# A change to a kernel

A Trainium2 kernel in raw Bass. Each change is traced through the code before it is run; then its result is given, and at the end why.

## The inputs

From the reference program:

~~~python
D_MODEL = 1024
BATCH = 1
SEQ = 512
DEPTH = 2
N_MIXERS = 2
N_GDN_LAYERS = (DEPTH + 1) // 2
N_DIFF_LAYERS = DEPTH // 2
GDN_HEADS = 8
GDN_DK = 128
GDN_DV = 128
GDN_QK = GDN_HEADS * GDN_DK
GDN_V = GDN_HEADS * GDN_DV
GDN_CONV = 4
GDN_CHUNK = 64
GDN_IN = 2 * GDN_QK + 2 * GDN_V + 2 * GDN_HEADS
DIFF_HEADS = 8
DIFF_HD = D_MODEL // (2 * DIFF_HEADS)
DIFF_IN = 3 * D_MODEL
DIFF_Q_BLOCK = 128
ROPE_THETA = 10000.0
FFN_HIDDEN = 2816
FFN_CONV = 3
DEEPNORM_ALPHA = (2.0 * DEPTH) ** 0.25
DEEPNORM_BETA = (8.0 * DEPTH) ** -0.25
LN_EPS = 1e-5
RMS_EPS = 1e-6
kernel_name = "hybrid_gdn_diffattn_convffn_deepnorm"
_drawn_inputs = setup_inputs
def setup_inputs(seed: int = 0) -> dict:
    key = jax.random.key(seed)
    ks = jax.random.split(key, 24)
    f32 = jnp.float32
    nrm = lambda k, shape, s: jax.random.normal(k, shape, f32) * s
    x = jax.random.normal(ks[0], (BATCH, SEQ, D_MODEL), f32)
    offset = jax.random.randint(ks[1], (BATCH, 1), 0, 4096, dtype=jnp.int32)
    positions = offset + jnp.arange(SEQ, dtype=jnp.int32)[None, :]
    ng, nd = N_GDN_LAYERS, N_DIFF_LAYERS
    conv_ch = 2 * GDN_QK + GDN_V
    dt = jnp.exp(jax.random.uniform(ks[2], (ng, GDN_HEADS), f32, math.log(1e-3), math.log(1e-1)))
    return {
        "x": x,
        "positions": positions,
        "gdn_w_in": nrm(ks[3], (ng, D_MODEL, GDN_IN), D_MODEL ** -0.5),
        "gdn_conv_w": nrm(ks[4], (ng, GDN_CONV, conv_ch), GDN_CONV ** -0.5),
        "gdn_a_log": jnp.log(jax.random.uniform(ks[5], (ng, GDN_HEADS), f32, 1.0, 16.0)),
        "gdn_dt_bias": dt + jnp.log(-jnp.expm1(-dt)),
        "gdn_norm_w": 1.0 + nrm(ks[6], (ng, GDN_DV), 0.02),
        "gdn_w_out": nrm(ks[7], (ng, GDN_V, D_MODEL), GDN_V ** -0.5 * DEEPNORM_BETA),
        "diff_w_in": nrm(ks[8], (nd, D_MODEL, DIFF_IN), D_MODEL ** -0.5),
        "diff_lam_q1": nrm(ks[9], (nd, DIFF_HD), 0.1),
        "diff_lam_k1": nrm(ks[10], (nd, DIFF_HD), 0.1),
        "diff_lam_q2": nrm(ks[11], (nd, DIFF_HD), 0.1),
        "diff_lam_k2": nrm(ks[12], (nd, DIFF_HD), 0.1),
        "diff_subln_w": 1.0 + nrm(ks[13], (nd, 2 * DIFF_HD), 0.02),
        "diff_w_out": nrm(ks[14], (nd, D_MODEL, D_MODEL), D_MODEL ** -0.5 * DEEPNORM_BETA),
        "ffn_w_up": nrm(ks[15], (DEPTH, D_MODEL, 2 * FFN_HIDDEN), D_MODEL ** -0.5),
        "ffn_conv_w": nrm(ks[16], (DEPTH, FFN_CONV, 2 * FFN_HIDDEN), FFN_CONV ** -0.5),
        "ffn_conv_b": nrm(ks[17], (DEPTH, 2 * FFN_HIDDEN), 0.01),
        "ffn_w_down": nrm(ks[18], (DEPTH, FFN_HIDDEN, D_MODEL), FFN_HIDDEN ** -0.5 * DEEPNORM_BETA),
        "ln_mix_g": 1.0 + nrm(ks[19], (DEPTH, D_MODEL), 0.02),
        "ln_mix_b": nrm(ks[20], (DEPTH, D_MODEL), 0.01),
        "ln_ffn_g": 1.0 + nrm(ks[21], (DEPTH, D_MODEL), 0.02),
        "ln_ffn_b": nrm(ks[22], (DEPTH, D_MODEL), 0.01),
    }
def setup_inputs(seed=0):
    import zlib
    import numpy as np
    out = dict(_drawn_inputs(seed))
    spreads = {}
    factors = {'gdn_norm_w': 24.165,
     'diff_lam_q1': 34.724,
     'diff_lam_k1': 50.096,
     'diff_lam_k2': 33.04,
     'diff_subln_w': 24.876,
     'ffn_conv_b': 8.0,
     'ln_mix_b': 3.1,
     'ln_ffn_b': 3.054,
     'diff_lam_q2': 8.0}
    for name, (base, spread) in spreads.items():
        noise = np.random.default_rng([zlib.crc32(name.encode()), seed]).standard_normal(out[name].shape)
        drawn = base * np.exp(spread * noise) if base else spread * noise
        out[name] = __import__('jax').numpy.asarray(drawn.astype(out[name].dtype))
    for name, factor in factors.items():
        out[name] = (out[name] * factor).astype(out[name].dtype)
    return out
~~~

## The kernel

This version passes the check below. Parts that the changes do not touch are left out, as marked.

~~~python
from contextlib import ExitStack
import itertools
import math
import numpy as np
import concourse.bass as bass
from concourse import mybir
F32 = mybir.dt.float32
F32R = mybir.dt.float32r
BF16 = mybir.dt.bfloat16
I32 = mybir.dt.int32
ALU = mybir.AluOpType
ACT = mybir.ActivationFunctionType
AX = mybir.AxisListType
ds = bass.ds
P = 128
T = 512
NT = T // P
D = 1024
KT = D // P
# ... lines 20 to 22 left out
FFN = 2816
JT = FFN // P
# ... lines 25 to 32 left out
SLOT = 1024
RAW = 2
WS = 4
# ... lines 36 to 44 left out
            (8, 0, 1, 3), (9, 1, 0, 0), (9, 1, 1, 0), (10, 1, 0, 1), (10, 1, 1, 1), (11, 1, 0, 2), (11, 1, 1, 2),
            (12, 1, 0, 3), (12, 1, 1, 3), (13, 0, 0, 4), (13, 0, 1, 4), (14, 1, 0, 4), (14, 1, 1, 4), (15, 0, 0, 5),
            (15, 0, 1, 5), (15, 1, 0, 5), (15, 1, 1, 5)]
HELD = WS
OUT_BANKS = [[(0, 1), (2, 3), (4, 6), (5, 7)], [(0, 1), (2, 3), (4, 5), (6, 7)], [(0, 1), (4, 5), (6, 7), (2, 3)],
# ... lines 50 to 56 stand in the diff
C_DOWN = [C_UP[0] + 2 * JT, 0]
C_V = C_DOWN[0] + JT
C_QK = C_V + KT
C_ATT_OUT = C_QK + 2 * HEADS
C_UP[1] = C_ATT_OUT + HEADS
C_DOWN[1] = C_UP[1] + 2 * JT
CHUNKS = C_DOWN[1] + JT
T_GDN_IN = 0
T_UP = [T_GDN_IN + 4 * HEADS, 0]
T_QK = T_UP[0] + 2 * JT
T_UP[1] = T_QK + 2 * HEADS
BOTH = (0, 1)
def numbered(keys):
    return {k: i + 1 for i, k in enumerate(keys)}, len(keys)
def levels(first=(), then=(), inside=()):
    keys = []
    for s in LEVELS:
        keys += [f"P{s}", *(first if s == LEVELS[0] else [f"{k}{s}" for k in inside])]
# ... lines 75 to 81 left out
O_AT, O_N = numbered(["o1", "og", "hi", "lo"])
# ... lines 83 to 86 left out
IA, IA_N = numbered(["q tap", "q silu", "q sq", "q hi", "k tap", "k silu", "k sq", "k hi", "q ln", "q exp", "k ln",
                     "k exp"])
ID, ID_N = numbered(["q1", "q2", "q lo", "k1", "k2", "k lo", "q norm", "k norm"])
# ... lines 90 to 101 left out
def build(nc, a):
    ctx = ExitStack()
    with ctx:
# ... lines 105 to 109 left out
        x_hi = sb("x_hi", [P, KT, T], F32R)
        x_lo = sb("x_lo", [P, KT, T], F32R)
        y_at = nc.sbuf_base
        sb("scratch", [P, KT, T])
        raw = sb("raw", [P, RAW, SLOT])
        w_hi = sb("w_hi", [P, WS, SLOT], F32R)
        w_lo = sb("w_lo", [P, WS, SLOT], F32R)
        u_hi = sb("u_hi", [P, JT, T], F32R)
        u_lo = sb("u_lo", [P, JT, T], F32R)
# ... lines 119 to 125 left out
        after = sb("after", [P, P])
# ... lines 127 to 156 left out
        uh_at = y_at + (KT * T + RAW * SLOT + 2 * SLOT * WS) * 4
        ul_at = uh_at + JT * T * 4
        free_at = {"y": y_at, "uh0": uh_at, "ul0": ul_at, "uh": uh_at + HEADS * T * 4, "ul": ul_at + HEADS * T * 4}
        def place(region, slot, name, shape, dt=F32):
            return nc.alloc_sbuf_tensor_at(name, shape, dt, offset=free_at[region] + slot * slot_bytes)
        rows = place("uh", 0, "rows", [P, 5, P])
        w_ab = place("uh", 2, "w_ab", [P, KT, 2 * HEADS])
        wab_hi = place("uh0", 0, "wab_hi", [P, KT, P], F32R)
        wab_lo = place("uh0", 2, "wab_lo", [P, KT, P], F32R)
        abT = place("uh0", 4, "abT", [P, T])
        from_mid = place("uh0", 5, "from_mid", [P, P])
        gcol_t = place("uh0", 7, "gcol_t", [P, P])
        ang, turns = place("y", 4, "ang", [P, T]), place("y", 5, "turns", [P, T])
        pos_i = place("y", 6, "pos_i", [P, T], I32)
        lamp = place("y", 7, "lamp", [P, 2, HD])
        acc_a = place("y", 0, "acc_a", [P, 2, T])
        acc_b = place("y", 2, "acc_b", [P, 2, T])
        qT, kT, vT, gT = ([place("y", 4 * e + i, f"{n}T{e}", [P, T]) for e in BOTH] for i, n in enumerate("qkvg"))
        sq_q = place("uh", 13, "sq_q", [P, T])
        sq_k = place("ul", 13, "sq_k", [P, T])
# ... lines 177 to 179 left out
        def pair(name, slot, shape=(P, NT, P)):
            return [place("uh", slot, f"{name}0", list(shape)), place("ul", slot, f"{name}1", list(shape))]
        PB, ROW, KD, ER, DT, DD, LT, TM, TT, RW, RV, QD = (pair(n, i) for i, n in enumerate(
# ... lines 183 to 185 left out
        v_tok = place("y", 0, "v_tok", [P, NT, D])
        qk_raw = [place("uh", i, f"qk_raw{i}", [P, T]) for i in range(2)]
        rope1 = [place("uh", 2 + i, f"rope1{i}", [P, T]) for i in range(2)]
        rope2 = [place("uh", 4 + i, f"rope2{i}", [P, T]) for i in range(2)]
        qr = place("uh", 6, "qr", [P, T])
        kr = place("uh", 8, "kr", [P, T])
        vh = place("uh", 9, "vh", [P, NT, P])
        Eb = [[place("ul", 2 * i + c, f"Eb{i}{c}", [P, T]) for c in range(2)] for i in range(2)]
        Pm = [place("ul", 4 + i, f"Pm{i}", [P, T]) for i in range(2)]
        PTs = [place("ul", 6 + i, f"PTs{i}", [P, T]) for i in range(2)]
        att_sq = place("ul", 8, "att_sq", [P, T])
        att_rms = place("ul", 9, "att_rms", [P, 2, NT])
        att_o = place("ul", 10, "att_o", [P, T])
        att_col = place("ul", 11, "att_col", [P, 2, 3, 2])
        gdn_hi = [place("uh", 4 * i, f"gdn_hi{i}", [P, SLOT], F32R) for i in range(3)] + [place("y", 0, "gdn_hi3", [P, SLOT], F32R)]
        gdn_lo = [place("uh", 4 * i + 2, f"gdn_lo{i}", [P, SLOT], F32R) for i in range(3)] + [
            place("y", 2, "gdn_lo3", [P, SLOT], F32R)]
        att_hi = [place("y", 0, "att_hi0", [P, SLOT], F32R), place("y", 4, "att_hi1", [P, SLOT], F32R),
# ... lines 204 to 213 stand in the diff
                    return hi[c - base - WS], lo[c - base - WS]
            return w_hi[:, c % WS, :], w_lo[:, c % WS, :]
        bank = [ctx.enter_context(nc.psum_tensor(f"bank{i}", [P, T], F32)) for i in range(8)]
        def X(e, i):
            return bank[2 + 3 * e + i]
        raw_loaded = [sem(f"raw_loaded{i}") for i in range(RAW)]
        hi_ready, lo_ready, chunk_done = sem("hi_ready"), sem("lo_ready"), sem("chunk_done")
# ... lines 221 to 240 left out
        tb_done, ln_act, ln_dve, ln_pool = sem("tb_done"), sem("ln_act"), sem("ln_dve"), sem("ln_pool")
        f_act, f_dve = sem("f_act"), sem("f_dve")
        v_psum, v_out = sem("v_psum"), sem("v_out")
# ... lines 244 to 251 left out
        def wait_done(eng, stage, tb, half):
            kind, count = DONE[stage, tb, half]
            eng.wait_ge(tb_done if kind == "half" else chunk_done, count)
        def fcw(l, j, t):
            return vec[:, l, ds(j * 2 * JT + t, 1)] if j < 2 else vec[:, 2, ds(l * 2 * JT + t, 1)]
        def fcb(l, t):
            return vec[:, 3, ds(l * 2 * JT + t, 1)]
# ... lines 259 to 267 left out
        rows_dram = nc.dram_tensor("decay_rows", (HEADS, T), F32, kind="Internal").ap()
# ... lines 269 to 271 left out
            return w[:, ds(col, P)].rearrange("(k p) n -> p k n", p=P)
        def split_hi(act, base, it, r):
            s = (base + r) % WS
            act.wait_ge(raw_loaded[(base + r) % RAW], 16 * ((base + r) // RAW + WS // RAW * it + 1))
# ... lines 276 to 281 stand in the diff
            nc.vector.tensor_tensor(w_lo[:, s, :], raw[:, (base + r) % RAW, :], w_hi[:, s, :].bitcast(F32),
                                    ALU.subtract).then_inc(lo_ready, 1)
        def hold_hi(act, c, free):
            act.wait_ge(raw_loaded[c % RAW], 16 * (c // RAW + 1))
            act.wait_ge(*free)
            nc.scalar.activation(chunk_at(c)[0][:, :], raw[:, c % RAW, :], ACT.Copy).then_inc(hi_ready, 1)
        def hold_lo(dve, c):
            dve.wait_ge(hi_ready, c + 1)
            hi, lo = chunk_at(c)
            nc.vector.tensor_tensor(lo[:, :], raw[:, c % RAW, :], hi[:, :].bitcast(F32),
                                    ALU.subtract).then_inc(lo_ready, 1)
# ... lines 293 to 300 left out
        def _(sp):
            def load(base, it, r, src, first=False):
                if not first:
                    sp.wait_ge(lo_ready, base + WS * it + r - RAW + 1)
                nk, nn = src.shape[1], src.shape[2]
                dst = raw[:, (base + r) % RAW, 0:nk * nn].rearrange("p (k n) -> p k n", k=nk)
                sp.dma_start(dst, src).then_inc(raw_loaded[(base + r) % RAW], 16)
            def load_gdn(it, r, first=False):
                tile = ORDER[r % 4] * HEADS + r // 4
                load(C_GDN_IN, 2 * it, r, tile_of(w_gdn, (2 * it + tile) * P), first)
            def load_rows(c, w, k, n=D, col=0):
                load(c, 0, 0, w[k * P:(k + 1) * P, col:col + n].rearrange("(k p) n -> p k n", p=P))
            def load_up(l):
                with sp.Fori(0, JT // 2) as it:
                    for r in range(4):
                        load(C_UP[l], it, r, tile_of(a["ffn_w_up"][l], (r % 2) * FFN + (2 * it + r // 2) * P))
            def load_down(l):
                for k in range(JT):
                    load_rows(C_DOWN[l] + k, a["ffn_w_down"][l], k)
# ... lines 320 to 323 left out
            load_gdn(0, 0, first=True)
# ... lines 325 to 329 left out
            load_gdn(0, 1, first=True)
# ... lines 331 to 377 left out
            for i, v in enumerate(("diff_lam_q1", "diff_lam_k1", "diff_lam_q2", "diff_lam_k2")):
                param(lamv[:, i, :], a[v][0].partition_broadcast(P), lam_loaded)
            load_down(0)
            for k in range(KT):
                load_rows(C_V + k, w_att, k, D, 2 * D)
            with sp.Fori(0, PAIRS) as it:
                for r in range(4):
                    load(C_QK, it, r, tile_of(w_att, (r % 2) * D + (2 * it + r // 2) * P))
# ... lines 386 to 391 left out
            for tb in range(NT):
                rows_out = a["out"][0, tb * P:(tb + 1) * P, :]
                if tb < POOL_TB[3]:
# ... lines 395 to 406 left out
        def _(pool):
# ... lines 408 to 438 left out
            for i, s in enumerate(LEVELS):
# ... lines 440 to 456 left out
            with pool.Fori(0, PAIRS) as it:
                for e in BOTH:
# ... lines 459 to 467 left out
            def affine(i):
                for tb in range(POOL_TB[i]):
                    y = x_tok[:, tb, :]
                    if tb == 0:
                        pool.wait_ge(gb_loaded, 32 * (i + 1))
                    pool.wait_ge(ln_dve, LN[i, "n", tb])
                    nc.gpsimd.tensor_tensor(y, y, gb[:, 0, :], ALU.mult).then_inc(ln_pool, 1)
                    pool.wait_ge(ln_pool, LP[i, "g", tb])
# ... lines 476 to 482 stand in the diff
                nc.gpsimd.tensor_tensor(rope1[kind][:, :], qk_raw[kind][:, :], cos[:, :],
                                        ALU.mult).then_inc(rope_pool, 1)
            def take_v(g):
# ... lines 486 to 491 stand in the diff
                    rope_cos(h + 1, kind)
                pool.wait_ge(t_pe, 1 + TP_N * h + TP["pv"])
                take_v(h + 1)
            affine(3)
        @block.scalar
        def _(act):
            def hi(j, tb):
                for half in range(2):
                    act.wait_ge(turned, stage_x(j, tb, half))
                    nc.scalar.activation(tokens(x_hi, tb, half), turned_bank(j, tb, half), ACT.Copy).then_inc(x_hi_ready, 1)
            act.wait_ge(eps_ready, 1)
            nc.scalar.activation(small[:, 9:10], eps[:, 1:2], ACT.Copy)
            hi(0, 0)
            hi(0, 1)
            split_hi(act, 0, 0, 0)
            hi(0, 2)
            hi(0, 3)
            act.wait_ge(wab_loaded, 16)
            act.wait_ge(wab_zero, 2)
            nc.scalar.activation(wab_hi[:, :, 0:2 * HEADS], w_ab[:, :, :], ACT.Copy).then_inc(wab_act, 1)
            split_hi(act, 0, 0, 1)
# ... lines 513 to 515 left out
            split_hi(act, C_GDN_IN, 0, 2)
            def gate(h, e):
                act.wait_ge(chunk_done, 4 * h + 1)
                nc.scalar.activation(gT[e][:, :], bank[0][:, :], ACT.Silu).then_inc(bank_read[0], 1)
            act.wait_ge(ab_psum, 1)
            nc.scalar.activation(abT[0:2 * HEADS, :], bank[2][0:2 * HEADS, :], ACT.Copy).then_inc(abT_act, 1)
            split_hi(act, C_GDN_IN, 0, 3)
            act.wait_ge(masks_ready, N_MASKS)
            nc.scalar.activation(ones_r[:, :], ones[:, :], ACT.Copy)
# ... lines 525 to 538 left out
            nc.scalar.activation(gcol_t[0:NT * HEADS, :], bank[2][0:NT * HEADS, 192:192 + P], ACT.Copy).then_inc(ab_act, 1)
            gate(0, 0)
            act.wait_ge(taps_ready, 1)
            def tap(h, r):
                act.wait_ge(chunk_done, 4 * h + r + 1)
                act.wait_ge(in_act, 1 + IA_N * h + (IA["q silu"] if r == 3 else 0))
                if r == 1 and not (isinstance(h, int) and h == 0):
                    act.wait_ge(in_v_act, VA_N * h)
                nc.scalar.activation(scr[:, r % 2, :], bank[r % 2][:, :], ACT.Copy,
# ... lines 548 to 555 left out
            def square_hi(h, i):
                if i == 0:
                    if not (isinstance(h, int) and h == 0):
# ... lines 559 to 562 left out
                nc.scalar.activation(sq_hi[:, :], sq_qk[i][:, :], ACT.Copy).then_inc(in_act, 1)
# ... lines 564 to 587 left out
            def step(h, e, more):
# ... lines 589 to 592 left out
                def copied(s):
                    pe("tt" if s == LEVELS[0] else f"tt{s}")
                    nc.scalar.activation(TT[e][:, :, :], v3(X(e, 1 if s == LEVELS[0] else 2)), ACT.Copy).then_inc(d_act, 1)
                def values(n):
                    pe(f"v{n}")
                    nc.scalar.activation(S_V[e][:, 1, :], X(e, 1)[:, n * P:(n + 1) * P], ACT.Copy).then_inc(d_act, 1)
                if not more:
                    split_hi(act, C_GDN_IN, h, 7)
                silu(h, e, 3)
                pe("lt")
                nc.scalar.activation(LT[e][:, :, :], v3(X(e, 0)), ACT.Copy).then_inc(d_act, 1)
                if more:
                    split_hi(act, C_GDN_IN, h, 7)
                    gate(h + 1, 1 - e)
                    differences(h + 1, 1 - e)
                else:
                    hold_hi(act, C_GDN_OUT + WS, (d_dve, D_DVE0 + h * DVE_N))
                copied(LEVELS[0])
                if more:
                    split_hi(act, C_GDN_IN, h, 8)
                    tap(h + 1, 1)
                copied(LEVELS[1])
                if not more:
                    hold_hi(act, C_GDN_OUT + WS + 1, (o_dve, O_N * h))
# ... lines 617 to 620 left out
                else:
                    hold_hi(act, C_GDN_OUT + WS + 2, (o_dve, O_N * h))
                copied(LEVELS[3])
                if more:
                    square_hi(h + 1, 0)
                    tap(h + 1, 2)
                    split_hi(act, C_GDN_IN, h, 9)
                else:
                    hold_hi(act, C_GDN_OUT + WS + 3, (o_dve, O_N * h))
# ... lines 630 to 632 left out
                nc.scalar.activation(WN[e][:, :, :], v3(X(e, 0)), ACT.Copy, scale=-1.0).then_inc(d_act, 1)
# ... lines 634 to 641 left out
                if more:
                    split_hi(act, C_GDN_IN, h, 10)
# ... lines 644 to 667 left out
            split_hi(act, C_GDN_IN, 0, 4)
# ... lines 669 to 683 left out
            split_hi(act, C_GDN_IN, 0, 5)
            split_hi(act, C_GDN_IN, 0, 6)
# ... lines 686 to 697 left out
            def split(c):
                split_hi(act, c, 0, 0)
            def mixer_out(l):
# ... lines 701 to 706 left out
                hi(j, 0)
                hi(j, 1)
# ... lines 709 to 712 left out
                hi(j, 2)
                hi(j, 3)
            def split_up(l, r):
                c = C_UP[l] + r
                act.wait_ge(raw_loaded[c % RAW], 16 * (c // RAW + 1))
                act.wait_ge(chunk_done, c - HEADS + 1)
                nc.scalar.activation(w_hi[:, c % WS, :], raw[:, c % RAW, :], ACT.Copy).then_inc(hi_ready, 1)
            def down(l):
                i, j, b = 2 * l + 1, 2 * l + 2, C_DOWN[l]
                for k in range(2, JT):
                    split(b + k)
                    if l == 0 and k in (6, 9):
                        t, count = (sin, 10) if k == 6 else (cos, 18)
                        act.wait_ge(rope_dve, count)
                        nc.scalar.activation(t[:, :], t[:, :], ACT.Sin).then_inc(rope_act, 1)
# ... lines 728 to 750 stand in the diff
                        b = bank[UP_BANKS[l][r]] if isinstance(it, int) else bank[r % 2]
                        s, gate = r // 2, r % 2 == 0
                        p = JT * l + 2 * it + s
                        if not isinstance(it, int) or r >= 2:
                            split_hi(act, C_UP[l], it, r + 2)
                        acc = (acc_a if gate else acc_b)[:, s, :]
                        t = 2 * it + s + (0 if gate else JT)
                        act.wait_ge(chunk_done, C_UP[l] + 4 * it + r + 1)
# ... lines 759 to 763 left out
                        else:
                            act.wait_ge(f_dve, 1 + 4 * p + 3)
                            nc.scalar.activation(u_hi[:, ds(2 * it + s, 1), :].rearrange("p a t -> p (a t)"), acc,
                                                 ACT.Copy).then_inc(f_act, 1)
                tiles(0)
                with act.Fori(1, JT // 2) as it:
                    tiles(it)
# ... lines 771 to 786 stand in the diff
                                     scale=(HD ** -0.5 if kind == 0 else 1.0)).then_inc(bank_read[kind], 1)
            def step(it, r):
                h = 2 * it + r
                more = not (isinstance(h, int) and h == HEADS - 1)
# ... lines 791 to 797 left out
                def turned_p(qb):
                    W = (qb + 1) * P
                    act.wait_ge(t_pe, 1 + h * TP_N + TP["turn", qb])
                    nc.scalar.activation(PTs[qb % 2][:, 0:W], bank[2][:, 0:W], ACT.Copy).then_inc(t_act, 1)
                exps(0)
                if not (isinstance(h, int) and h == 0):
# ... lines 804 to 806 left out
                split_hi(act, C_QK, it, 2 * r + 4)
                if not more:
                    split_hi(act, C_QK, it, 2 * r + 5)
# ... lines 810 to 813 left out
                else:
                    hold_hi(act, C_ATT_OUT + 4, (v_head, HEADS))
                exps(3)
                turned_p(2)
                if more:
                    split_hi(act, C_QK, it, 2 * r + 5)
                else:
                    hold_hi(act, C_ATT_OUT + 5, (v_head, HEADS))
                turned_p(3)
                if not more:
                    hold_hi(act, C_ATT_OUT + 6, (rope_head, R_DVE0 + RD_N * h + RD["kr"]))
                    hold_hi(act, C_ATT_OUT + 7, (rope_head, R_DVE0 + RD_N * h + RD["kr"]))
# ... lines 826 to 829 left out
                act.wait_ge(n_dve, ND_N * h + ND["ms"])
                nc.scalar.activation(att_rms[:, 1, :], att_rms[:, 0, :], ACT.Sqrt, bias=bias_rms_small,
                                     scale=SMALL * SMALL).then_inc(n_act, 1)
            def out_hi(h):
# ... lines 834 to 843 stand in the diff
                    step(it, r)
            step(0, HEADS - 1)
            out_hi(HEADS - 1)
            mixer_out(1)
# ... lines 848 to 850 left out
        def _(dve):
# ... lines 852 to 854 left out
            for i, s in enumerate([*bank_read, in_act, in_dve, d_pe, d_dve, d_act, d_pool, f_act, f_dve,
# ... lines 856 to 859 left out
            def lo(j, tb):
                for half in range(2):
                    dve.wait_ge(x_hi_ready, stage_x(j, tb, half))
                    nc.vector.tensor_tensor(tokens(x_lo, tb, half), turned_bank(j, tb, half),
                                            tokens(x_hi, tb, half).bitcast(F32), ALU.subtract).then_inc(x_split, 1)
            lo(0, 0)
            lo(0, 1)
            split_lo(dve, 0, 0, 0)
            lo(0, 2)
            lo(0, 3)
# ... lines 870 to 872 left out
            split_lo(dve, 0, 0, 1)
            split_lo(dve, 0, 0, 2)
# ... lines 875 to 919 left out
            def square_lo(h, i):
                dve.wait_ge(in_act, 1 + IA_N * h + IA["qk"[i] + " hi"])
# ... lines 922 to 940 left out
            def out_lo(h, e):
# ... lines 942 to 944 left out
                dve.wait_ge(o_dve, O_N * h + O_AT["hi"])
# ... lines 946 to 965 left out
            def step(h, e, more, first=False):
# ... lines 967 to 1007 left out
                if not first:
                    normed(h - 1, 1 - e)
                if not more:
                    split_lo(dve, C_GDN_IN, h, 7)
# ... lines 1012 to 1033 left out
                if more:
                    tap(h + 1, 1, 0)
                    if not first:
                        out_hi(h - 1, 1 - e)
                added(1)
                if more:
                    tap(h + 1, 1, 1)
                    if not first:
                        out_lo(h - 1, 1 - e)
                else:
                    hold_lo(dve, C_GDN_OUT + 5)
# ... lines 1045 to 1049 left out
                else:
                    hold_lo(dve, C_GDN_OUT + 6)
                added(2)
                if more:
                    split_lo(dve, C_GDN_IN, h, 8)
# ... lines 1055 to 1061 left out
                else:
                    hold_lo(dve, C_GDN_OUT + 7)
                for n in range(NT - 1):
                    pe(f"S{n}")
                    S, new = S_V[e][:, 0, :], X(e, 0)[:, n * P:(n + 1) * P]
                    if n == 0:
                        nc.vector.tensor_copy(S, new).then_inc(d_dve, 1)
                        if more:
                            split_lo(dve, C_GDN_IN, h, 9)
# ... lines 1071 to 1077 left out
                if more:
                    split_lo(dve, C_GDN_IN, h, 10)
# ... lines 1080 to 1089 left out
            split_lo(dve, C_GDN_IN, 0, 3)
# ... lines 1091 to 1093 left out
            split_lo(dve, C_GDN_IN, 0, 4)
# ... lines 1095 to 1105 left out
            split_lo(dve, C_GDN_IN, 0, 5)
            split_lo(dve, C_GDN_IN, 0, 6)
            dve.wait_ge(place_ready, 1)
            dve.wait_ge(masks_ready, N_MASKS)
            step(0, 0, True, first=True)
# ... lines 1111 to 1116 left out
            def stats(i, tb):
                def own(*key):
                    dve.wait_ge(ln_dve, LN[i, *key])
                for half in range(2):
                    wait_done(dve, ST_OUT[i], tb, half)
                    z = x_tok[:, tb, half * T:(half + 1) * T]
                    psum = bank[OUT_BANKS[i][tb][half]][:, :]
                    nc.vector.scalar_tensor_tensor(z, z, ALPHA, psum, ALU.mult,
                                                   ALU.add).then_inc(ln_dve, 1)
                for half in range(2):
                    own("z", tb, half)
                    nc.vector.bn_stats(bn[:, tb, half, :], x_tok[:, tb, half * T:(half + 1) * T]).then_inc(ln_dve, 1)
                own("bn", tb, 1)
                nc.vector.bn_aggr(mv[:, tb, :], bn[:, tb, :, :].rearrange("p a b -> p (a b)")).then_inc(ln_dve, 1)
                own("mv", tb)
            def scaled(i, tb):
                y, mean, rstd = x_tok[:, tb, :], mv[:, tb, 0:1], std[:, tb:tb + 1]
                if tb >= POOL_TB[i]:
                    if tb == POOL_TB[i]:
# ... lines 1136 to 1140 left out
                if tb < POOL_TB[i]:
# ... lines 1142 to 1147 left out
            def split(c):
                split_lo(dve, c, 0, 0)
            def mixer_out(l):
                i, j = 2 * l, 2 * l + 1
                stats(i, 0)
                stats(i, 1)
                scaled(i, 0)
                scaled(i, 1)
                split(C_UP[l])
                lo(j, 0)
                split(C_UP[l] + 1)
                lo(j, 1)
                stats(i, 2)
                split(C_UP[l] + 2)
                stats(i, 3)
                split(C_UP[l] + 3)
                scaled(i, 2)
                scaled(i, 3)
                lo(j, 2)
                lo(j, 3)
            def table(t, shift, k):
# ... lines 1169 to 1173 left out
                for i, part in enumerate(two_pi_parts()):
# ... lines 1175 to 1201 left out
            def down(l):
                i, j, b = 2 * l + 1, 2 * l + 2, C_DOWN[l]
                for k in range(2, JT):
                    split(b + k)
# ... lines 1206 to 1211 left out
                        lambda_sums()
                    if l == 0 and k == 12:
                        lambda_rest()
                if l == 0:
                    hold_lo(dve, C_V)
# ... lines 1217 to 1237 stand in the diff
                        b = bank[UP_BANKS[l][r]] if isinstance(it, int) else bank[r % 2]
                        s, gate = r // 2, r % 2 == 0
                        p = JT * l + 2 * it + s
                        if not isinstance(it, int) or r >= 2:
                            split_lo(dve, C_UP[l], it, r + 2)
                        acc = (acc_a if gate else acc_b)[:, s, :]
                        t = 2 * it + s + (0 if gate else JT)
# ... lines 1245 to 1258 left out
                                                    u_hi[:, slot, :].rearrange("p a t -> p (a t)").bitcast(F32),
                                                    ALU.subtract).then_inc(f_dve, 1)
                tiles(0)
                with dve.Fori(1, JT // 2) as it:
                    tiles(it)
# ... lines 1264 to 1272 stand in the diff
                name = "qk"[kind]
                last = R_DVE0 + RD_N * g
                dve.wait_ge(rot_pe, 2 * g + kind + 1)
                nc.vector.tensor_tensor(rope2[kind][:, :], bank[4 + kind][:, :], sin[:, :], ALU.mult).then_inc(rope_head, 1)
                dve.wait_ge(rope_head, last + RD["rope2 " + name])
                dve.wait_ge(rope_pool, 2 * g + kind + 1)
                dst = (qr, kr)[kind]
                nc.vector.tensor_tensor(dst[:, :], rope1[kind][:, :], rope2[kind][:, :], ALU.add).then_inc(rope_head, 1)
# ... lines 1281 to 1294 left out
            def out_lo(h):
                slot = ds(h, 1)
                dve.wait_ge(n_act, NA_N * h + NA["hi"])
# ... lines 1298 to 1300 left out
            def step(it, r):
                h = 2 * it + r
                first = isinstance(h, int) and h == 0
                more = not (isinstance(h, int) and h == HEADS - 1)
# ... lines 1305 to 1323 left out
                if not first:
                    row_factor(h - 1)
                maxima(0)
                if not first:
# ... lines 1328 to 1330 left out
                if not first:
# ... lines 1332 to 1334 left out
                split_lo(dve, C_QK, it, 2 * r + 4)
                if not more:
                    split_lo(dve, C_QK, it, 2 * r + 5)
                maxima(3)
                mix(2)
                if not more:
                    hold_lo(dve, C_ATT_OUT + 4)
                mix(3)
                if more:
                    split_lo(dve, C_QK, it, 2 * r + 5)
                    rope(h + 1, 0)
                else:
                    hold_lo(dve, C_ATT_OUT + 5)
# ... lines 1348 to 1350 left out
                if not more:
                    hold_lo(dve, C_ATT_OUT + 6)
# ... lines 1353 to 1356 left out
            split_lo(dve, C_QK, 0, 3)
# ... lines 1358 to 1365 left out
            hold_lo(dve, C_ATT_OUT + 7)
# ... lines 1367 to 1370 left out
        def _(pe):
# ... lines 1372 to 1382 left out
            def tile(base, it, it_tile, r, t):
                pe.wait_ge(lo_ready, base + WS * it + r + 1)
                pe.wait_ge(bank_read[t % 2], it_tile + 1)
                s = (base + r) % WS
                for k in range(KT):
                    block_products(t % 2, s, k, k == KT - 1)
            def unit(i, tb, k, c, K, hi, lo, held, done, which=BOTH):
                pe.wait_ge(lo_ready, c + 1)
                tok, (high, low) = slice(tb * P, (tb + 1) * P), chunk_at(c)
                for half in which:
                    out, cols = bank[OUT_BANKS[i][tb][half]][:, :], slice(half * T, (half + 1) * T)
                    nc.tensor.matmul(out, hi[:, k, tok], high[:, cols], start=(k == 0), stop=False)
                    nc.tensor.matmul(out, hi[:, k, tok], low[:, cols], start=False, stop=False)
                    ins = nc.tensor.matmul(out, lo[:, k, tok], high[:, cols], start=False, stop=(k == K - 1))
                    if held and half == 1:
                        ins.then_inc(chunk_done, 1)
                    elif done:
                        ins.then_inc(tb_done, 1)
            def block_products(b, s, k, last, cols=slice(0, T)):
                hi, lo = (w[:, s, k * P:(k + 1) * P] for w in (w_hi, w_lo))
                out = bank[b][:, cols]
                nc.tensor.matmul(out, hi, x_hi[:, k, cols], start=(k == 0), stop=False)
                nc.tensor.matmul(out, hi, x_lo[:, k, cols], start=False, stop=False)
                ins = nc.tensor.matmul(out, lo, x_hi[:, k, cols], start=False, stop=last)
                if last and cols.stop == T:
                    ins.then_inc(chunk_done, 1)
            def project(h, q0, q1):
                for q in range(q0, q1):
                    r, k, i = q // (3 * KT), q // 3 % KT, q % 3
# ... lines 1412 to 1414 left out
                    w, x = ((w_hi, x_hi), (w_hi, x_lo), (w_lo, x_hi))[i]
                    last = (k, i) == (KT - 1, 2)
                    ins = nc.tensor.matmul(bank[r % 2][:, :], w[:, r, k * P:(k + 1) * P], x[:, k, :],
                                           start=(k, i) == (0, 0), stop=last)
                    if last:
                        ins.then_inc(chunk_done, 1)
            def square_sum(h, e, i):
                pe.wait_ge(in_act, 1 + IA_N * h + IA["qk"[i] + " hi"])
                nc.tensor.matmul(X(e, i)[:, :], ones_r[:, :], sq_hi[:, :], start=True, stop=False)
                pe.wait_ge(in_dve, 1 + ID_N * h + ID["qk"[i] + " lo"])
                nc.tensor.matmul(X(e, i)[:, :], ones_r[:, :], sq_lo[:, :], start=False,
                                 stop=True).then_inc(in_sums, 1)
            def mixer_unit(l, tb, k, which=BOTH):
                unit(2 * l, tb, k, (C_GDN_OUT, C_ATT_OUT)[l] + k, HEADS, u_hi, u_lo, tb == NT - 1, k == HEADS - 1, which)
            def step(h, e, more):
# ... lines 1430 to 1466 left out
                def at(t):
# ... lines 1468 to 1478 left out
                four(0, at(LM), None, turn=True)
# ... lines 1480 to 1486 left out
                four(0, at(LT), at(TM))
                dve("A")
                four(1, at(TM), None, turn=True)
# ... lines 1490 to 1500 left out
                four(0, at(LT), at(TM))
                four(2, at(TM), None, turn=True)
# ... lines 1503 to 1508 left out
                four(0, at(LT), at(TM))
                four(2, at(TM), None, turn=True)
# ... lines 1511 to 1516 left out
                four(0, at(LT), at(TM))
                four(2, at(TM), None, turn=True)
# ... lines 1519 to 1528 left out
                for n in range(NT):
# ... lines 1530 to 1538 left out
                    if n == 0:
                        four(0, at(RW), at(TT))
# ... lines 1541 to 1554 left out
                assert done[0] == 12 * KT
# ... lines 1556 to 1562 left out
            for k in range(KT):
                block_products(0, 0, k, k == KT - 1, early)
            pe.wait_ge(wab_dve, 1)
            pe.wait_ge(x_split, stage_x(0, 3, 1))
            for k in range(KT):
                nc.tensor.matmul(bank[2][:, :], wab_hi[:, k, :], x_hi[:, k, :], start=(k == 0), stop=False)
                nc.tensor.matmul(bank[2][:, :], wab_hi[:, k, :], x_lo[:, k, :], start=False, stop=False)
                ins = nc.tensor.matmul(bank[2][:, :], wab_lo[:, k, :], x_hi[:, k, :], start=False, stop=(k == KT - 1))
            ins.then_inc(ab_psum, 1)
            for k in range(KT // 2):
# ... lines 1573 to 1581 left out
            for k in range(KT // 2, KT):
                block_products(0, 0, k, k == KT - 1, late)
            project(0, 3 * KT, 3 * KT + 6)
# ... lines 1585 to 1591 left out
            project(0, 3 * KT + 6, 3 * KT + 12)
# ... lines 1593 to 1595 left out
            project(0, 3 * KT + 12, 9 * KT)
# ... lines 1597 to 1602 left out
            project(0, 9 * KT, 12 * KT)
            pe.wait_ge(vec_ready, 4)
            square_sum(0, 0, 1)
            with pe.Fori(0, PAIRS - 1) as it:
                for e in BOTH:
# ... lines 1608 to 1610 left out
            def up_tile(l, r, cols):
# ... lines 1612 to 1614 left out
                for k in range(KT):
                    if k % 4 == 0:
                        pe.wait_ge(x_split, stage_x(2 * l + 1, (cols.stop - 1) // P, k // 4))
                    block_products(UP_BANKS[l][r], (C_UP[l] + r) % WS, k, k == KT - 1, cols)
            def turn_out(i, tb):
                if tb < POOL_TB[i]:
                    pe.wait_ge(ln_pool, LP[i, "b", tb])
                else:
                    pe.wait_ge(ln_dve, LN[i, "y", tb, 1])
                turn(i + 1, tb)
            def ffn_start(l):
# ... lines 1626 to 1629 left out
                turn_out(2 * l, 2)
                up_tile(l, 3, early)
                turn_out(2 * l, 3)
                for r in range(4):
                    up_tile(l, r, late)
            def ffn(l):
                for r in range(4, 8):
                    tile(C_UP[l], 0, T_UP[l] // 2 + (1 if r < 6 else 3), r, r)
                with pe.Fori(1, JT // 2 - 1) as it:
                    for r in range(4, 8):
                        tile(C_UP[l], it, T_UP[l] // 2 + 2 * it + r // 2, r, r)
            def down_unit(l, tb, k, last_block=NT - 1):
                unit(2 * l + 1, tb, k, C_DOWN[l] + k, JT, u_hi, u_lo, tb == last_block, k == JT - 1)
            def down(l):
                pe.wait_ge(f_dve, 1 + 4 * (JT * l + 1))
                for tb in (1, 2, 3):
                    down_unit(l, tb, 0, 0)
                pe.wait_ge(bank_read[0], T_UP[l] // 2 + JT + 1)
                pe.wait_ge(bank_read[1], T_UP[l] // 2 + JT + 1)
                down_unit(l, 0, 0, 0)
                for k in range(1, JT - HELD):
                    pe.wait_ge(f_dve, 1 + 4 * (JT * l + k + 1))
                    for tb in range(NT):
                        down_unit(l, tb, k)
                for tb in range(NT):
# ... lines 1655 to 1662 stand in the diff
                    mixer_unit(l, 2, k)
                for k in range(HEADS):
                    if k in (3, 5):
                        turn_out(2 * l, k // 4)
                    mixer_unit(l, NT - 1, k)
# ... lines 1668 to 1673 left out
            for tb in BOTH:
                mixer_unit(0, tb, HEADS - 1)
            mixer_rest(0)
            ffn_start(0)
            ffn(0)
            down(0)
            def v_unit(tb, k):
# ... lines 1681 to 1700 stand in the diff
                    if k == 0:
                        pe.wait_ge(lo_ready, C_QK + 2 * g + kind + 1)
                        pe.wait_ge(bank_read[kind], T_QK // 2 + g + 1)
                    block_products(kind, (C_QK + 2 * odd + kind) % WS, k, k == KT - 1)
            def rotate(g, kind):
                wait_read(pe, kind, T_QK // 2 + g)
                nc.tensor.matmul(bank[4 + kind][:, :], swap[:, :], qk_raw[kind][:, :], start=True,
                                 stop=True).then_inc(rot_pe, 1)
# ... lines 1709 to 1714 left out
            def step(it, r):
                h = 2 * it + r
                last = isinstance(h, int) and h == HEADS - 1
# ... lines 1718 to 1750 left out
                def values(qb):
                    act("PT", qb)
                    for kb_ in range(qb + 1):
                        ins = nc.tensor.matmul(bank[3][:, qb * P:(qb + 1) * P], PTs[qb % 2][:, kb_ * P:(kb_ + 1) * P],
                                               vh[:, kb_, :], start=(kb_ == 0), stop=(kb_ == qb))
                    if qb == NT - 1:
# ... lines 1757 to 1763 stand in the diff
                scores(1)
                fill(3, 4)
                if not first:
                    turned_out(h - 1)
                fill(4, 5)
                turn(0)
                scores(2)
                pe.wait_ge(v_head, h + 1)
                if not first:
                    pe.wait_ge(n_dve, ND_N * (h - 1) + ND["lo"])
# ... lines 1774 to 1782 left out
                if not last:
                    rotate(h + 1, 0)
                turn(3)
                fill(13, 15)
                values(3)
                fill(15, 16)
# ... lines 1789 to 1796 stand in the diff
                    step(it, r)
            step(0, HEADS - 1)
            pe.wait_ge(t_act, 1 + (HEADS - 1) * TA_N + TA["exp", 3, 1])
            mixer_unit(1, 2, 0)
# ... lines 1801 to 1804 left out
            for k in (HEADS - 2, HEADS - 1):
                pe.wait_ge(n_dve, ND_N * (k + 1))
                for tb in BOTH:
# ... lines 1808 to 1822 left out
ND, ND_N = numbered(["oc", "ms", "inv", "flag", "o", "lo"])
NA, NA_N = numbered(["sq", "std", "hi"])
# ... lines 1825 to 1830 left out
def finished():
    last = [C_GDN_OUT + HEADS - 1, C_DOWN[0] + JT - 1, C_V + KT - 1, C_ATT_OUT + HEADS - 1, C_DOWN[1] + JT - 1]
    at, n = {}, 0
    for stage, tb, half in itertools.product(range(5), range(NT), range(2)):
        if half == 1 and tb == NT - 1:
            at[stage, tb, half] = "chunk", last[stage] + 1
# ... lines 1837 to 1845 stand in the diff
              for tb in range(NT)]
    if i % 2 == 0:
        parts = [stats[0], stats[1], affine[0], affine[1], stats[2], stats[3], affine[2], affine[3]]
    else:
        parts = [p for tb in range(NT) for p in (stats[tb], affine[tb])]
    return [(i, *key) for part in parts for key in part]
LN, _ = numbered([key for i in range(2 * DEPTH) for key in norm_steps(i)])
LN_START = list(itertools.accumulate([0] + [len(norm_steps(i)) for i in range(2 * DEPTH)]))
LP, _ = numbered([(i, key, tb) for i in range(2 * DEPTH) for tb in range(POOL_TB[i]) for key in ("g", "b")])
LP_START = list(itertools.accumulate([0] + [2 * n for n in POOL_TB]))
# ... lines 1856 to 1860 left out
def kernel(**inputs):
# ... lines 1862 to 1867 left out
    aps = {n: nc.dram_tensor(f"in_{n}", v.shape, mybir.dt.from_np(v.dtype), kind="ExternalInput").ap()
           for n, v in arrays.items()}
    aps["out"] = nc.dram_tensor("out_x", (1, T, D), F32, kind="ExternalOutput").ap()
# ... lines 1871 to 1873 left out
~~~

## The check

Each version is built for the chip and then run in the instruction-level simulator with its race detector on. The run must end, and the outputs must be finite and agree with the reference within bounds. A version can fail by a data race, a semaphore race, a deadlock, NaN or inf, wrong values, a read of memory that it has not written, or a refusal by the build. The simulator fills memory that was never written with NaN and refuses most reads of bytes that still belong to an earlier tile.

## Change 1, to the kernel above

~~~diff
--- before.py
+++ after.py
@@ -50,7 +50,7 @@
              [(0, 1), (2, 3), (4, 5), (6, 7)]]
 TURN_BANKS = [OUT_BANKS[1], OUT_BANKS[0], OUT_BANKS[1], OUT_BANKS[2]]
 UP_BANKS = [(0, 1, 2, 3), (0, 1, 4, 5)]
-POOL_TB = [0, 2, 0, 2]
+POOL_TB = [0, 1, 0, 2]
 C_GDN_IN = 0
 C_GDN_OUT = C_GDN_IN + 4 * HEADS
 C_UP = [C_GDN_OUT + HEADS, 0]
@@ -204,10 +204,11 @@
                   place("uh", 0, "att_hi2", [P, SLOT], F32R), place("uh", 4, "att_hi3", [P, SLOT], F32R)]
         att_lo = [place("y", 2, "att_lo0", [P, SLOT], F32R), place("y", 6, "att_lo1", [P, SLOT], F32R),
                   place("uh", 2, "att_lo2", [P, SLOT], F32R), place("uh", 11, "att_lo3", [P, SLOT], F32R)]
-        v_hi = [place("y", 4 * i, f"v_hi{i}", [P, SLOT], F32R) for i in BOTH]
-        v_lo = [place("y", 4 * i + 2, f"v_lo{i}", [P, SLOT], F32R) for i in BOTH]
+        v_places = [(region, 4 * i) for region in ("y", "uh0", "ul0", "ul") for i in BOTH]
+        v_hi = [place(region, s, f"v_hi{i}", [P, SLOT], F32R) for i, (region, s) in enumerate(v_places)]
+        v_lo = [place(region, s + 2, f"v_lo{i}", [P, SLOT], F32R) for i, (region, s) in enumerate(v_places)]
         def chunk_at(c):
-            if C_V <= c < C_V + 2:
+            if C_V <= c < C_V + KT:
                 return v_hi[c - C_V], v_lo[c - C_V]
             for base, hi, lo in ((C_GDN_OUT, gdn_hi, gdn_lo), (C_ATT_OUT, att_hi, att_lo)):
                 if base + WS <= c < base + HEADS:
@@ -276,6 +277,10 @@
             if not (isinstance(it, int) and base + WS * it + r < WS):
                 act.wait_ge(chunk_done, base + WS * it + r - WS + 1)
             nc.scalar.activation(w_hi[:, s, :], raw[:, (base + r) % RAW, :], ACT.Copy).then_inc(hi_ready, 1)
+        def split_hi_after(act, c, count):
+            act.wait_ge(raw_loaded[c % RAW], 16 * (c // RAW + 1))
+            act.wait_ge(chunk_done, count)
+            nc.scalar.activation(w_hi[:, c % WS, :], raw[:, c % RAW, :], ACT.Copy).then_inc(hi_ready, 1)
         def split_lo(dve, base, it, r):
             s = (base + r) % WS
             dve.wait_ge(hi_ready, base + WS * it + r + 1)
@@ -476,7 +481,6 @@
                     nc.gpsimd.tensor_tensor(y, y, gb[:, 1, :], ALU.add).then_inc(ln_pool, 1)
             affine(1)
             pool.wait_ge(rope_act, 2)
-            pool.wait_ge(v_out, 2 * NT)
             def rope_cos(g, kind):
                 wait_read(pool, kind, T_QK // 2 + g)
                 pool.wait_ge(rope_head, R_DVE0 - RD_N + RD_N * g + (RD["qr"] if kind == 0 else RD["kr"]))
@@ -486,6 +490,7 @@
                 nc.gpsimd.tensor_copy(vh[:, :, :], v_tok[:, :, ds(g * P, P)]).then_inc(v_head, 1)
             rope_cos(0, 0)
             rope_cos(0, 1)
+            pool.wait_ge(v_out, 2 * NT)
             take_v(0)
             with pool.Fori(0, HEADS - 1) as h:
                 for kind in range(2):
@@ -728,23 +733,27 @@
                     if l == 0 and k == 10:
                         act.wait_ge(lam_dve, 2)
                         nc.scalar.activation(small[:, 2:4], small[:, 0:2], ACT.Exp).then_inc(lam_act, 1)
+                u_free = (chunk_done, C_DOWN[0] + JT - HELD)
                 if l == 0:
                     hold_hi(act, C_V, (f_dve, 1 + 4 * JT))
                     hold_hi(act, C_V + 1, (lam_dve, LAM_DVE))
                 load_sqrt()
                 deviation(i, 0)
+                if l == 0:
+                    hold_hi(act, C_V + 2, u_free)
                 deviation(i, 1)
                 if l == 0:
+                    hold_hi(act, C_V + 3, u_free)
                     hi(j, 0)
+                    hi(j, 1)
                 deviation(i, 2)
                 if l == 0:
-                    hi(j, 1)
-                    split(C_V + 2)
-                    split(C_V + 3)
+                    hi(j, 2)
                 deviation(i, 3)
                 if l == 0:
-                    hi(j, 2)
                     hi(j, 3)
+                    for k in range(HELD, KT):
+                        hold_hi(act, C_V + k, u_free)
             def ffn(l):
                 def tiles(it):
                     for r in range(4):
@@ -771,16 +780,19 @@
             mixer_out(0)
             ffn(0)
             down(0)
-            for k in range(4, KT + 2):
-                split_hi(act, C_V, 0, k)
-            for tb in range(NT):
+            def take_values(tb):
                 for half in range(2):
                     wait_done(act, ST_V, tb, half)
                     nc.scalar.activation(v_tok[:, tb, half * T:(half + 1) * T], bank[2 * tb + half][:, :],
                                          ACT.Copy).then_inc(v_out, 1)
+            split_hi_after(act, C_QK, C_V)
+            split_hi_after(act, C_QK + 1, C_V)
+            for tb in range(NT - 1):
+                take_values(tb)
             act.wait_ge(lam_dve, LAM_DVE)
             def take(g, kind):
-                act.wait_ge(chunk_done, C_QK + 2 * g + kind + 1)
+                first = isinstance(g, int) and g == 0
+                act.wait_ge(chunk_done, C_QK + 2 * g + kind + 1 - (KT - HELD if first else 0))
                 if not (isinstance(g, int) and g == 0):
                     act.wait_ge(rope_pool, 2 * g + kind - 1)
                 nc.scalar.activation(qk_raw[kind][:, :], bank[kind][:, :], ACT.Copy,
@@ -834,10 +846,11 @@
                 act.wait_ge(n_pe, h + 1)
                 nc.scalar.activation(u_hi[:, ds(h, 1), :].rearrange("p a t -> p (a t)"), bank[3][:, :], ACT.Copy,
                                      scale=att_w).then_inc(n_act, 1)
+            split_hi_after(act, C_QK + 2, C_V)
             take(0, 0)
-            split_hi(act, C_QK, 0, 2)
+            split_hi_after(act, C_QK + 3, C_V)
             take(0, 1)
-            split_hi(act, C_QK, 0, 3)
+            take_values(NT - 1)
             step(0, 0)
             with act.Fori(0, PAIRS - 1) as it:
                 for r in (1, 2):
@@ -1217,21 +1230,24 @@
                     hold_lo(dve, C_V + 1)
                 stats(i, 0)
                 scaled(i, 0)
+                if l == 0:
+                    hold_lo(dve, C_V + 2)
                 stats(i, 1)
                 scaled(i, 1)
                 if l == 0:
+                    hold_lo(dve, C_V + 3)
                     lo(j, 0)
+                    lo(j, 1)
                 stats(i, 2)
                 scaled(i, 2)
+                stats(i, 3)
                 if l == 0:
-                    lo(j, 1)
-                    split(C_V + 2)
-                    split(C_V + 3)
-                stats(i, 3)
+                    lo(j, 2)
                 scaled(i, NT - 1)
                 if l == 0:
-                    lo(j, 2)
                     lo(j, 3)
+                    for k in range(HELD, KT):
+                        hold_lo(dve, C_V + k)
             def ffn(l):
                 def tiles(it):
                     for r in range(4):
@@ -1264,9 +1280,8 @@
             mixer_out(0)
             ffn(0)
             down(0)
-            for k in range(4, KT + 2):
-                split_lo(dve, C_V, 0, k)
-            split_lo(dve, C_QK, 0, 2)
+            for r in range(3):
+                split_lo(dve, C_QK, 0, r)
             dve.wait_ge(rope_act, 2)
             dve.wait_ge(lam_dve, LAM_DVE)
             def rope(g, kind):
@@ -1655,8 +1670,8 @@
                     for k in range(JT - HELD, JT):
                         if tb == 0:
                             pe.wait_ge(f_dve, 1 + 4 * (JT * l + k + 1))
-                        if l == 0 and tb == NT - 1 and k == JT - HELD + 2:
-                            turn_out(1, 0)
+                        if l == 0 and tb == NT - 1 and k >= JT - 2:
+                            turn_out(1, k - JT + 2)
                         down_unit(l, tb, k)
             def mixer_rest(l):
                 for k in range(HELD + 1 - l, HEADS):
@@ -1681,20 +1696,12 @@
                 if k == 0:
                     pe.wait_ge(x_split, stage_x(2, tb, 1))
                 unit(1, tb, k, C_V + k, KT, x_hi, x_lo, tb == NT - 1, k == KT - 1)
-            v_unit(0, 0)
-            turn_out(1, 1)
-            v_unit(0, 1)
-            v_unit(1, 0)
-            v_unit(1, 1)
-            turn_out(1, 2)
-            for tb, k in itertools.product(BOTH, (2, 3)):
+            for tb, k in itertools.product(range(NT), range(HELD)):
+                if (tb, k) in ((1, 0), (2, 2)):
+                    turn_out(1, tb + 1)
                 v_unit(tb, k)
-            turn_out(1, 3)
-            for tb, k in itertools.product((2, 3), range(HELD)):
+            for tb, k in itertools.product(range(NT - 1), range(HELD, KT)):
                 v_unit(tb, k)
-            for k in range(HELD, KT):
-                for tb in range(NT):
-                    v_unit(tb, k)
             def project_qk(g, odd, p0, p1):
                 for p in range(p0, p1):
                     kind, k = p // KT, p % KT
@@ -1757,7 +1764,8 @@
                         ins.then_inc(t_pe, 1)
                 first = isinstance(h, int) and h == 0
                 fill(0, 1)
-                rotate(h, 1)
+                if not first:
+                    rotate(h, 1)
                 fill(1, 3)
                 pe.wait_ge(rope_head, R_DVE0 + RD_N * h + RD["kr"])
                 scores(0)
@@ -1789,8 +1797,12 @@
                 act("PT", NT - 1)
             pe.wait_ge(v_out, 2)
             project_qk(0, 0, 0, 2 * KT)
-            pe.wait_ge(v_out, 2 * NT)
+            pe.wait_ge(v_out, 2 * (NT - 1))
             rotate(0, 0)
+            v_unit(NT - 1, HELD)
+            rotate(0, 1)
+            for k in range(HELD + 1, KT):
+                v_unit(NT - 1, k)
             step(0, 0)
             with pe.Fori(0, PAIRS - 1) as it:
                 for r in (1, 2):
@@ -1837,9 +1849,10 @@
         else:
             n += 1
             at[stage, tb, half] = "half", n
+    at[ST_V, NT - 1, 1] = "chunk", C_QK + 2
     return at
+ST_OUT, ST_V = [0, 1, 3, 4], 2
 DONE = finished()
-ST_OUT, ST_V = [0, 1, 3, 4], 2
 def norm_steps(i):
     stats = [[("z", tb, 0), ("z", tb, 1), ("bn", tb, 0), ("bn", tb, 1), ("mv", tb)] for tb in range(NT)]
     affine = [[("inv", tb), ("n", tb)] if tb < POOL_TB[i] else [("c", tb), ("inv", tb), ("y", tb, 0), ("y", tb, 1)]
~~~

### Trace

1. The diff, in order:
- `POOL_TB[1]` 2→1: engine choice for norm 1, block 1, and the LN and LP tables.
- `v_places`: eight value chunks, in y, uh0, ul0 and ul; `chunk_at` covers `C_V..C_V+7`.
- `split_hi_after`: a w slot write with a chosen `chunk_done` count.
- Pool: the `v_out >= 8` wait moves behind `rope_cos(0, 0)` and `rope_cos(0, 1)`.
- ACT and DVE `down`: hold chunks 2..7 behind `u_free`, and reorder hi/lo.
- ACT: `take_values`, QK chunks 0..3, and the count in `take`. DVE: `split_lo` of `C_QK` 0..2.
- PE: `turn_out(1, 0)` and `(1, 1)` inside the last down block, new v_unit order, `rotate(0, 1)` before the step, `v_out` wait 8→6, block 3's k=4..7 after the first QK projection.
- `DONE`: value block 3, half 1, becomes chunk `C_QK + 2`.

2. Is `POOL_TB` consistent? `norm_steps`, LP, `turn_out`, `affine` and `scaled` all derive from it. For i=1 the order is stats and affine per tb, and DVE runs stats 0, scaled 0, ..., stats 3, scaled 3. The added lo and hold calls count on other semaphores. Consistent in the printed lines.

3. Do the value chunks overlap live u slots? Taking a T-wide fp32 slot of 2048 bytes, chunks 2 and 3 take uh0 slots 0..7. Chunks 4 and 5 take ul0 slots 0..7. Region ul starts 8 slots on, so chunks 6 and 7 take ul0 8..15. `u_free` is `chunk_done >= C_DOWN[0] + 18`. The k=0 increment and those of k=1..17 give 18, and each comes after all four blocks of its k, so u slots 0..17 are finished. Matmuls complete in program order. DVE follows through `hi_ready`. Closed.

4. Can the new turns deadlock? `turn_out(1, 1)` stands before `down_unit(0, 3, 21)`. It needs DVE `scaled(1, 1)`, behind `hold_lo(C_V + 2)`, behind ACT's hold, whose `u_free` was met at k=17. Stats 1 needs only block 1, finished before block 3 starts. `turn_out(1, 2)` at (1,0) needs scaled 2, behind lo(j,1), whose turn was issued. `turn_out(1, 3)` at (2,2) needs scaled 3, behind lo(j,2), whose turn was issued at (1,0). No cycle.

5. Do chunk order and raw slots hold? ACT and DVE both take `C_V..C_V+7`, then `C_QK`, `C_QK+1`, `C_QK+2`. SP's load of c waits for lo of c-2. The w slots now pass from down chunks 18..21 to QK 0..3, and `chunk_done >= C_V` proves those four consumed. Closed.

6. Do the counts agree? Block 3's k=0..3 bring `chunk_done` to C_V+4, the two projections to C_V+6, and k=4..7 to C_V+10 = C_QK+2. `take(0, kind)` waits for C_V+5+kind, which matches. Block 3 half 0 still makes the last value `tb_done` increment. `split_hi(C_QK, 0, 4)` waits for C_QK+1, later than needed, hence safe.

7. Can `take_values(0)` overwrite y chunks 0 and 1 while block 3 needs them? All k=0..3 units of all blocks precede (0,4), so `tb_done` for block 0 implies they are finished. Pool, ACT and DVE meanwhile write rope1, qk_raw, rope2, qr and kr at uh0 slots 8..16, outside the chunks. ACT's Eb and PTs overlap chunks 6 and 7, but ACT first passes `take_values(NT - 1)`, which waits for C_QK+2. Closed.

8. Pool's early `rope_cos` reads qk_raw after `wait_read`, and `take_v(0)` keeps its `v_out >= 8`. Closed.

9. What does the lowered PE wait release? Value outputs use banks (0,1), (2,3), (4,5), (6,7). Projection waits `v_out >= 2`, for banks 0 and 1. Rotation writes banks 4 and 5 after `v_out >= 6`. Banks 6 and 7 hold block 3 until ACT executes `take_values(NT - 1)`, which raises `v_out` from 6 to 8. The old `pe.wait_ge(v_out, 2 * NT)` ordered every later PE write after that read.

10. Is that order restored before banks 6 and 7 are rewritten? In `step(0, 0)` PE does fill(0,1), fill(1,3), `rope_head >= R_DVE0 + RD["kr"]`, `scores(0)`, `scores(1)`, fill, turn(0), `scores(2)`, and only then `v_head >= 1`. `v_head` carries `v_out >= 8`, but it comes after three score groups.

11. Could the kr wait carry it? kr comes from DVE `rope(0, 1)`, which waits `rot_pe` (rotate(0,1), issued before v_unit(3,5)), `rope_head` and `rope_pool`. Pool's `rope_cos(0, 1)` needs ACT's `take(0, 1)`, and ACT issues that before `take_values(NT - 1)`. The fill's project waits on `lo_ready` of C_QK+2 and `bank_read`, also earlier than that call. None reaches block 3's evacuation.

12. Which banks do scores use? The body of `scores` is left out. Projection has 0 and 1, turned P bank 2, values bank 3, rotation 4 and 5. At the end, `t_act` for `"exp", 3, 1` is awaited right before `mixer_unit(1, 2, 0)`, whose banks are (6,7). This points to score outputs in 6 and 7, whether for every block or for odd ones; either choice has `scores(0)` or `scores(1)` write them before `v_head`. A wait inside `scores` on the preceding head's exps would have no predecessor at h=0. Whether another wait hides there cannot be seen.

13. The consequence: PE can start scores in bank 6 or 7 while ACT still reads block 3's values. The Trainium skill's PSUM page says a TensorE write and a ScalarE read of one bank and quadrant together raise a collision. The simulator's race detector needs only the missing order.

14. Forecast: placement, counts and turns close. The weak place is the score write to banks 6 and 7 against `take_values(NT - 1)`, left unordered in the printed lines by the wait of 6. No earlier certain fault was found, so a data race is expected first; the doubt is the unprinted body of `scores`.

Verdict before the run: it fails with a data race (chance of passing: 30 in 100).

### Result

The version failed with a data race.

~~~text
PsumBankConflict: PSUM bank conflict (core 0): Activation READ(bank6) and the earlier PE WRITE(bank6) both use PSUM bank 6, partitions 0-31, and nothing orders them: the earlier instruction is PE instruction #3814 and engine Activation is only synchronized with PE instructions through #3797.
Prior Instruction I-8057 :  PE Matmult out=[dt.float32@bank6_set:[[512, 128], [1, 256]]] in=[dt.float32@kr_108_set:[[512, 64], [1, 256]], dt.float32@qr_107_set+128:[[512, 64], [1, 128]]] start_tensor_calc=True stop_tensor_calc=False tile_size=(64, 128) tile_position=(0, 0) 
Current Instruction I-2033 : ACT Activation wait:S[tb_done]>=21 out=[dt.float32@v_tok_100_set+3072:[[4096, 128], [1, 512]]] in=[dt.float32@bank6_set:[[512, 128], [1, 512]], 0, 1, 0] func=ActivationFunctionType.Copy  update:S[v_out]++1
~~~

## Trying a fix

Steps 9 to 13 found it. PE #3814, a 256-column matmul on `kr` and `qr+128`, likely `scores(1)`, wrote bank6 while Activation, synchronized through #3797, waited for `tb_done>=21`. The lowered wait needs its complement, `v_out >= 8`, before `scores(0)`, which covers banks 6 and 7.

~~~diff
--- before.py
+++ after.py
@@ -1769,4 +1769,6 @@
                 fill(1, 3)
                 pe.wait_ge(rope_head, R_DVE0 + RD_N * h + RD["kr"])
+                if first:
+                    pe.wait_ge(v_out, 2 * NT)
                 scores(0)
                 scores(1)
~~~

Count 8 comes only after both ACT reads of block 3, so no score can enter bank 6 or 7 before them. `take_values(NT - 1)` needs `C_QK + 2`, reached before `step(0, 0)`, and ACT reaches it without any score, so no deadlock appears. The early fills use banks 0 and 1 only. `v_out` ends at 8, so the count is reachable. The remaining doubt is a fault in left-out lines that this one hid. Chance of passing: 86 in 100.

The patched version passed the check.

The pass confirms that PE's unordered score write was the fault, and `v_out >= 8` cures it. Whether `scores(0)` touches banks 6 and 7 rests on left-out lines. If it does not, the wait adds more order than needed and gives up the overlap of `scores(0)` with ACT's last value reads; before `scores(1)` would then be the other place. The patched version was not run on a chip.

## Why change 1 failed

Before a PSUM bank is written anew, the write must be ordered after the last read of the old contents, for example by a wait on that read's count or by a wait that carries it through another engine. Before the change, `pe.wait_ge(v_out, 2 * NT)` ahead of `rotate(0, 0)` gave PE that order for banks 2 to 7. The Trainium skill's PSUM page says that a TensorE write and a ScalarE read of one bank and quadrant at once raise `PSUM_COLLISION` and spoil the read; a score landing first would also overwrite the values. On a chip the values could come out wrong; the failing version was not run on one.

The trace in hindsight. The forecast was right. Steps 9 to 11 decided it, and they hold: the wait of 6 leaves block 3 in banks 6 and 7, and no `rot_pe`, `rope_head` or `rope_pool` wait reaches `take_values(NT - 1)`. Step 12 inferred the score banks from the tail wait before `mixer_unit(1, 2, 0)`, since the body of `scores` is left out; the message confirms bank 6 and shows that no hidden wait orders the pair. Step 12's choice between every block and odd blocks only stays open, because the patched version waits before `scores(0)`, which suits both. No second fault showed.

To carry over. When a semaphore wait before reuse of PSUM banks is lowered to a smaller count, list the banks the missing increments guard, find the first later write to each, and check that some wait, direct or through another engine, orders that write after the missing reads. Where the lowered wait stands before a loop or a repeated step, check the first pass in particular.
